# A change to a kernel

A Trainium2 kernel in raw Bass. Each change is traced through the code before it is run; then its result is given, and at the end why.

## The inputs

From the reference program:

~~~python
D_MODEL = 1024
BATCH = 1
SEQ = 512
DEPTH = 1
CHUNK = 64
N_ATTN_HEADS = 8
HEAD_DIM = 64
ATTN_WIDTH = N_ATTN_HEADS * HEAD_DIM
CONV_GROUPS = 8
CONV_WIDTH_CH = 512
CONV_K = 3
Q_BLOCK = 128
FFN_HIDDEN = int(math.ceil(8 * D_MODEL / 3 / 256) * 256)
RMS_EPS = 1e-6
_COLS = [ATTN_WIDTH, ATTN_WIDTH, ATTN_WIDTH, N_ATTN_HEADS,
         CONV_WIDTH_CH, CONV_WIDTH_CH, CONV_WIDTH_CH,
         D_MODEL, D_MODEL]
IN_COLS = sum(_COLS)
_SPLITS = list(np.cumsum(_COLS)[:-1])
N_MIXERS = 2
EXPAND = 2
BRANCH = EXPAND * D_MODEL
EPS = 1e-6
DA_HEAD = 64
DA_HEADS = BRANCH // (2 * DA_HEAD)
DA_VDIM = 2 * DA_HEAD
S5_GROUP = 16
S5_GROUPS = BRANCH // S5_GROUP
S5_STATE = 64
S5_CHUNK = 128
DT_MIN = 1e-3
DT_MAX = 1e-1
_drawn_inputs = setup_inputs
def setup_inputs(seed=0):
    out = dict(first_inputs(seed))
    for name, value in second_inputs(seed + 1).items():
        if name != "x":
            out[name + "_2"] = value
    return out
def setup_inputs(seed=0):
    import zlib
    import numpy as np
    out = dict(_drawn_inputs(seed))
    spreads = {}
    factors = {'l0_norm_g_2': 5.251,
     'l0_q_norm_g_2': 8.0,
     'l0_k_norm_g_2': 8.0,
     'l0_lam_q1_2': 8.0,
     'l0_lam_k1_2': 8.0,
     'l0_lam_q2_2': 38.344,
     'l0_lam_k2_2': 30.376,
     'l0_head_norm_g_2': 25.613}
    for name, (base, spread) in spreads.items():
        noise = np.random.default_rng([zlib.crc32(name.encode()), seed]).standard_normal(out[name].shape)
        drawn = base * np.exp(spread * noise) if base else spread * noise
        out[name] = __import__('jax').numpy.asarray(drawn.astype(out[name].dtype))
    for name, factor in factors.items():
        out[name] = (out[name] * factor).astype(out[name].dtype)
    return out
~~~

## The kernel

This version passes the check below. Parts that the changes do not touch are left out, as marked.

~~~python
from contextlib import ExitStack
import concourse.bass as bass
from concourse import mybir
F32 = mybir.dt.float32
F32R = mybir.dt.float32r
ACT = mybir.ActivationFunctionType
ALU = mybir.AluOpType
AX_X = mybir.AxisListType.X
P = 128
S = 512
D = 1024
TB = S // P
# ... lines 13 to 16 left out
EPS = 1e-6
MASKED = -1e37
H1 = 8
H2 = 16
LAM0 = 0.2
QSEG = [0, 128, 384, 768]
KSEG = [0, 512, 896, 1152]
CAUSAL = 1280
C_Q, C_K, C_V, C_F, C_GB, C_GC, C_HC, C_SC, C_SA = 0, 512, 1024, 1536, 1544, 2056, 2568, 3080, 4104
PJ, SB, TBK = [0, 1, 2, 3], [4, 5], [6, 7]
HI4 = SB + TBK
# ... lines 28 to 32 left out
LASTJ = 10
# ... lines 34 to 36 left out
    def wait_ge(self, sem, value):
        if value > self.seen.get(sem.name, 0):
            self.seen[sem.name] = value
            self.e.wait_ge(sem, value)
# ... lines 41 to 48 left out
        self.slot = None
        self.behind = None
        self.last = None
# ... lines 52 to 55 left out
def flat(t):
    return t.rearrange("p a b -> p (a b)")
# ... lines 58 to 89 left out
        self.dn = len(self.h)
# ... lines 91 to 95 left out
        self.at = len(self.h)
# ... lines 97 to 107 left out
        last = len(self.h) - 1
        self.ot, self.w2 = {}, {}
# ... lines 110 to 121 left out
        count = [0, 0, 0]
# ... lines 123 to 125 left out
    def add(self, nk, nc, parts, special=None):
# ... lines 127 to 134 left out
class Order:
    def __init__(self, W):
        self.W, self.steps, self.owners = W, [], []
        self.turns = 0
        self.spare = [SB[0], TBK[0], SB[1], TBK[1], PJ[3]]
        self.whole()
        self.at, self.mm, n = {}, {}, {}
# ... lines 142 to 151 left out
        count = [0, 0]
# ... lines 153 to 158 left out
    def put(self, *step):
        self.steps.append(step)
    def split(self, n, upto):
        if n >= len(self.W.h):
            return
        h = self.W.h[n]
        while h.cut < min(upto, h.nk):
            if h.cut == 0 and h.special is None:
                h.slot = len(self.owners) % 2
                h.behind = self.owners[-2] if len(self.owners) >= 2 else None
                self.owners.append(n)
            self.put("split", n, h.cut // h.step)
            h.cut = min(h.cut + h.step, h.nk)
    def unit(self, n, total, nkt, *name):
        h = self.W.h[n]
        for i0 in range(0, nkt, 2):
# ... lines 175 to 182 left out
    def finish(self, gen):
        for _ in gen:
            pass
    def advance(self, gen, n):
        for _ in range(n):
            next(gen, None)
    def merge(self, a, na, b, nb):
        live, due = True, 0
        for _ in a:
            due += nb
            while live and due >= na:
                due -= na
                live = next(b, b) is not b
        self.finish(b)
    def bank(self):
        self.turns += 1
        return self.spare[self.turns % len(self.spare)]
    def whole(self):
        W, put, finish, advance, merge = self.W, self.put, self.finish, self.advance, self.merge
# ... lines 202 to 209 left out
        for tb in range(TB):
# ... lines 211 to 222 left out
        advance(kproj, 2)
        put("ft")
        put("lam")
        advance(kproj, 8)
        put("cum")
# ... lines 228 to 234 stand in the diff
                for m in range(2):
                    if ("th", j, i, m) not in self.steps:
                        finish(self.gate(j, i, m))
            for m in range(2):
                for s in range(2):
                    finish(self.unit(W.gt + 3 * j + 2, 16, 4, "br", j, m, s))
                put("mg", j, m)
        for a in range(2):
            for tb in range(TB):
# ... lines 244 to 254 stand in the diff
        for c in range(2):
            for i, k0 in enumerate(W.dn_k[c][:6 - 2 * c]):
# ... lines 257 to 261 left out
                for tb in range(TB):
                    finish(self.unit(n, 4 * W.h[n].nk, W.h[n].nk, "dn", c, i, tb))
        self.waiting = []
        gen = self.proj2(0)
        self.block_end(1, W.dn + 10, gen, (2, 4))
        finish(gen)
# ... lines 268 to 286 stand in the diff
                yield from self.unit(2 + 2 * which + a, 16, 4, "qk", which, a, j)
                if a == 1:
                    self.put("qko", which, j)
                yield
    def conv_and_gates(self):
        n = self.W.cv
        for j in range(4):
            for a in range(2):
                for i in range(3):
                    yield from self.unit(n, 12, 4, "cv", j, a, i)
                    if a == 1:
                        self.put("cvo", j, i)
                    yield
                n += 1
        for i, m in ((0, 0), (0, 1), (1, 0)):
            yield from self.gate(0, i, m)
    def gate(self, j, i, m):
        yield from self.unit(self.W.gt + 3 * j + i, 16, 8, "gt", j, i, m)
        self.put("th", j, i, m)
        yield
    def attn1(self):
        put = self.put
        put("rb", 0, self.bank())
# ... lines 310 to 343 stand in the diff
        for tb in range(3):
            put("xr", blk, tb)
# ... lines 346 to 360 left out
    def gate_up(self):
        for p, a, t in [(p, a, t) for p in range(2) for t in range(4) for a in range(2)]:
            yield from self.unit(self.W.mix + a, 32, 4, "gu", p, a, t)
            if a == 1 and p == 1:
# ... lines 365 to 377 stand in the diff
                elif j < LASTJ:
                    self.put("wt", j + 1, p - 3)
                    self.put("ws", j + 1, p - 3)
# ... lines 381 to 394 stand in the diff
            order = [(i, tb) for tb in range(TB) for i in range(2)]
        else:
            order = [(i, tb) for i in range(2) for tb in range(TB)]
        for i, tb in order:
            yield from self.unit(n + i, 16, 4, "pj", g, 0, i, tb)
            if i == 1:
                if tb > 0:
                    self.put("qs", g, tb - 1)
                self.put("qn", g, tb)
                self.waiting.append((g, tb))
                if tb >= 2:
                    self.put("qt", *self.waiting.pop(0), self.bank())
            yield
        tail = 0
        for i in range(2):
            for tb in range(TB):
                yield from self.unit(n + 2 + i, 16, 4, "pj", g, 1, i, tb)
                if tail == 0:
                    self.put("qs", g, TB - 1)
                elif tail < 3:
                    self.put("qt", *self.waiting.pop(0), self.bank())
                tail += 1
# ... lines 417 to 450 stand in the diff
            yield
# ... lines 452 to 458 stand in the diff
            put("p2", h - 1, self.bank())
            self.og_wait.append(h - 1)
        if now:
            put("cb", h, 3)
        if last:
            yield
# ... lines 465 to 479 stand in the diff
    x1_v = x1_d.rearrange("(t p) d -> t p d", p=P)
    x2_v = x2_d.rearrange("(t p) d -> t p d", p=P)
    o_v = out[0].rearrange("(t p) d -> t p d", p=P)
    W = Weights(A, ot_v)
    H = W.h
    order = Order(W)
    STEPS, MM = order.steps, order.mm
    with ExitStack() as ctx:
        def sbuf(stack, name, shape, dt=F32):
            return stack.enter_context(nc.sbuf_tensor(name, shape, dt))
        def both(stack, name, shape):
            with ExitStack() as c:
                plain = sbuf(c, f"{name}_f", shape)
            return plain, sbuf(stack, name, shape, F32R)
        def sem(name):
            return ctx.enter_context(nc.semaphore(name))
        ps = [ctx.enter_context(nc.psum_tensor(f"ps{i}", [P, 512], F32)) for i in range(8)]
# ... lines 497 to 507 left out
        ones = sbuf(ctx, "ones", [P, 1])
# ... lines 509 to 537 left out
        with ExitStack() as c:
            sh = [sbuf(c, f"sh{i}", [P, 4, 256], F32R) for i in range(4)]
            sl = [both(c, f"sl{i}", [P, 4, 256]) for i in range(4)]
            ts = [sbuf(c, f"ts{i}", [P, 4, 256]) for i in range(3)]
        sl_f, sl = [t[0] for t in sl], [t[1] for t in sl]
# ... lines 543 to 547 left out
        att = ExitStack()
        px = [sbuf(att, f"px{i}", [P, CAUSAL]) for i in range(4)]
        ab = [sbuf(att, f"ab{i}", [P, S]) for i in range(2)]
        qkh, qkl = [None, None], [None, None]
# ... lines 552 to 558 stand in the diff
        og = sbuf(att, "og", [P, TB, P])
        oc = sbuf(att, "oc", [P, S])
        osq = sbuf(att, "osq", [P, S])
        v2h = [both(att, f"v2h{i}", [P, TB, 256]) for i in range(2)]
        v2l = [both(att, f"v2l{i}", [P, TB, 256]) for i in range(2)]
# ... lines 564 to 570 stand in the diff
        nm2, ls2, rl2 = (sbuf(att, n, [P, 16]) for n in ("nm2", "ls2", "rl2"))
        rq = sbuf(att, "rq", [P, 3, 8])
        hn = sbuf(att, "hn", [P, 8])
        att.close()
        special = {
            "ya": (flat(yah[:, :, :]), flat(yal[:, :, :])), "ya2": (flat(yah[:, :, :]), flat(yal[:, :, :])),
            "k": (flat(kh[:, :, :]), flat(kl[:, :, :])), "q": (flat(qh[:, :, :]), flat(ql[:, :, :])),
            "gu0": (flat(guh[:, 0:4, :]), flat(gul[:, 0:4, :])), "gu4": (flat(guh[:, 4:8, :]), flat(gul[:, 4:8, :])),
# ... lines 579 to 585 stand in the diff
            "ot0": ("mm", H[W.at + 30].done), "ot1": ("mm", H[W.at + 31].done), "ot2": ("s2", QK_USED(6)),
        }
        def wide(n):
            h = H[n]
            return special[h.special] if h.special else (whi[h.slot][:, :], wlo[h.slot][:, :])
# ... lines 591 to 599 left out
        def OTH(k):
            return (hth[:, k, :] if k < 8 else qkh[0][:, k - 8, :] if k < 12 else
                    (x12[0][0][:], x12[0][1][:], qkh[1][:, 0, :], qkh[1][:, 1, :])[k - 12])
        def OTL(k):
            return (htl[:, k, :] if k < 8 else qkl[0][:, k - 8, :] if k < 12 else
                    (x12[1][0][:], x12[1][1][:], qkl[1][:, 0, :], qkl[1][:, 1, :])[k - 12])
        mm, hi, lod, lop = sem("mm"), sem("hi"), sem("lo_dve"), sem("lo_pool")
# ... lines 607 to 629 left out
        af_p, s_d, s_hi, s_lo = (sem(n) for n in ("af_p", "s_d", "s_hi", "s_lo"))
        t_p, blk_hi, blk_lo = (sem(n) for n in ("t_p", "blk_hi", "blk_lo"))
        snap_a, sg0_a, sg1_a, comb_d = (sem(n) for n in ("snap_a", "sg0_a", "sg1_a", "comb_d"))
        qsq_a, qss_d, qpow_p, qn_d, qt_pe, qk2_hi, qk2_lo = (
            sem(n) for n in ("qsq_a", "qss_d", "qpow_p", "qn_d", "qt_pe", "qk2_hi", "qk2_lo"))
        vz_a, vz_d = sem("vz_a"), sem("vz_d")
        ab_p, s2_pe, max2_d, exp2_a, rec2_d, p1_a, pn2_d, t2_pe, pt2_hi, pt2_lo, p2_pe, oc_a = (
            sem(n) for n in ("ab_p", "s2_pe", "max2_d", "exp2_a", "rec2_d", "p1_a", "pn2_d", "t2_pe", "pt2_hi", "pt2_lo",
                             "p2_pe", "oc_a"))
        ss_pe, hvar_d, hpow_p, og_p, to_pe, ot_d2, ot_hi, ot_lo, yo_d = (
            sem(n) for n in ("ss_pe", "hvar_d", "hpow_p", "og_p", "to_pe", "ot_d2", "ot_hi", "ot_lo", "yo_d"))
# ... lines 641 to 703 left out
        def _(e):
            pe = Once(e)
            free = {}
            def claim(b):
                for s, v in free.pop(b, ()):
                    pe.wait_ge(s, v)
            def three(n, o, c0, nat, xh, xl, kx, tok, first, last, kts, i0):
                h = H[n]
                wh, wl = wide(n)
                for kt in kts[i0:i0 + 2]:
                    pe.wait_ge(lop if h.pool else lod, order.lo[n, kt // h.step])
                    a, z = first and kt == kts[0], last and kt == kts[-1]
                    k, base = kx + kt - kts[0], kt * h.nc + c0
                    ah, al = xh(k)[:, tok], xl(k)[:, tok]
                    if nat:
                        cs = slice(base, base + min(512, h.nc))
                        e.matmul(o, ah, wh[:, cs], start=a, stop=False)
                        e.matmul(o, al, wh[:, cs], start=False, stop=False)
                        m = e.matmul(o, ah, wl[:, cs], start=False, stop=z)
                    else:
                        cs = slice(base, base + P)
                        e.matmul(o, wh[:, cs], ah, start=a, stop=False)
                        e.matmul(o, wh[:, cs], al, start=False, stop=False)
                        m = e.matmul(o, wl[:, cs], ah, start=False, stop=z)
                return m
            R4, R8 = range(4), range(8)
            EVERY = slice(0, S)
            for s in STEPS:
# ... lines 732 to 905 left out
                elif kind == "gp":
# ... lines 907 to 920 left out
                    for kt in (2 * (q % 2), 2 * (q % 2) + 1):
                        cs = slice(256 * kt + P * fb, 256 * kt + P * fb + P)
# ... lines 923 to 939 left out
                elif kind == "dn":
                    c, i, tb, i0 = a
# ... lines 942 to 950 left out
                elif kind == "pj":
                    g, vz, i, tb, i0 = a
# ... lines 953 to 955 left out
                    three(W.at + 4 * g + 2 * vz + i, ps[PJ[tb]][:, :], 0, True, HTH, HTL, 4 * i,
                          slice(P * tb, P * tb + P), i == 0, i == 1, R4, i0).then_inc(mm, 1)
                    free[PJ[tb]] = ([(vz_d, 2 * (4 * g + tb) + 2)] if vz else
                                    [(qsq_a, 4 * g + tb + 1), (qn_d, 4 * g + tb + 1)])
                elif kind == "qt":
                    g, tb, b = a
                    claim(b)
                    pe.wait_ge(qn_d, 4 * g + tb + 1)
                    for i in range(4):
                        m = e.transpose(ps[b][:, P * i:P * i + P], qn[tb % 3][:, P * i:P * i + P], ident[:])
# ... lines 966 to 987 stand in the diff
                    for qb in range(kb, TB):
                        pe.wait_ge(pn2_d, 4 * h + qb + 1)
                        m = e.transpose(ps[b][:, P * (qb - kb):P * (qb - kb) + P],
                                        px[2 * (h % 2)][:, QSEG[qb] + P * kb:QSEG[qb] + P * kb + P], ident[:])
                    m.then_inc(t2_pe, 1)
                    free[b] = [(pt2_lo, 4 * h + kb + 1)]
                elif kind == "p2":
# ... lines 995 to 1003 left out
                        e.matmul(o, vlo, pth2[:, ks], start=False, stop=False)
                        m = e.matmul(o, vhi, ptl2[:, ks], start=False, stop=kb == TB - 1)
# ... lines 1006 to 1019 stand in the diff
                    pe.wait_ge(og_p, h + 1)
                    for qb in range(TB):
                        m = e.transpose(ps[b][:, P * qb:P * qb + P], og[:, qb, :], ident[:])
                    m.then_inc(to_pe, 1)
# ... lines 1024 to 1039 stand in the diff
            def copy(out, in_, **how):
                return e.activation(out, in_, ACT.Copy, **how)
            e.dma_start(gpre[:], row_bc(A["norm_mix_pre"][0], D)).then_inc(gpre_in, 16)
# ... lines 1043 to 1045 left out
            e.activation(st[:, 62:63], neghalf[:, 0:1], ACT.Exp).then_inc(warm_a, 1)
            for s in STEPS:
                kind, a = s[0], s[1:]
                if kind == "split":
                    n, c = a
                    h, cs = H[n], chunk(n, c)
# ... lines 1052 to 1130 left out
                elif kind == "dv":
                    j, ev = a
                    for h in (2 * j, 2 * j + 1):
                        for qb in QBS1[ev]:
                            sl, c = sx[h % 2][:, QSEG[qb]:QSEG[qb] + P * (qb + 1)], 4 * (h % 2) + qb
# ... lines 1136 to 1150 left out
                elif kind == "th":
# ... lines 1152 to 1157 left out
                    e.activation(sx[i][:, 512 * m2:512 * m2 + 512], ps[PJ[2 * i + m2]][:, :], ACT.Tanh,
                                 scale=0.5).then_inc(tanh_a, 1)
# ... lines 1160 to 1165 left out
                elif kind == "bsq":
                    blk, = a
                    E = ends[blk]
                    for tb in range(TB):
                        act.wait_ge(mm, E["m0"](tb))
                        act.wait_ge(bsq_a, BSQ(blk, tb, 0) - 1)
                        e.activation(E["junk"], ps[PJ[tb]][:, :], ACT.Square,
                                     accum_out=st_at(8 * tb + 2)).then_inc(bsq_a, 1)
# ... lines 1174 to 1186 left out
                elif kind == "ch":
# ... lines 1188 to 1191 left out
                    e.activation(E["junk"], ps[HI4[tb]][:, :], ACT.Square, accum_out=st_at(o + 1)).then_inc(bsq_a, 1)
                    act.wait_ge(res_d, RES(blk, tb))
                    e.activation(E["tms"][tb % 3], E["xs"][tb], ACT.Square, accum_out=st_at(8 * tb)).then_inc(bsq_a, 1)
                    e.dma_start(E["dst"][tb], E["xs"][tb]).then_inc(x_out[tb], 16)
                elif kind == "guo":
# ... lines 1197 to 1199 left out
                    act.wait_ge(ht_lo, HT_ALL(1))
                    act.wait_ge(mm, MIX_DONE)
# ... lines 1202 to 1211 stand in the diff
                        n = W.mix + 2 * j + int(BLOCKS[p][1]) - 1
                        act.wait_ge(raw_in[n % 3], H[n].landed)
# ... lines 1214 to 1220 left out
                    copy(four(slot_of(j, p)[0]), block_of(j, p)).then_inc(blk_hi, 1)
# ... lines 1222 to 1258 left out
                elif kind == "qt":
# ... lines 1260 to 1267 left out
                    for i in range(2):
                        copy(qkh[g % 2][:, 2 * i:2 * i + 2, P * tb:P * tb + P], bv[:, 2 * i:2 * i + 2, :],
                             scale=gh[:, 2 + i:3 + i]).then_inc(qk2_hi, 1)
                elif kind == "vz":
                    g, tb = a
                    act.wait_ge(mm, MM["pj", g, 1, 1, tb, 2])
# ... lines 1274 to 1279 left out
                            act.wait_ge(x_out[q], 32)
                        act.wait_ge(mm, AT1_DONE)
# ... lines 1282 to 1294 stand in the diff
                    p1 = px[2 * (h % 2) + 1][:, QSEG[qb]:QSEG[qb] + P * (qb + 1)]
                    act.wait_ge(rec2_d, 2 * (4 * h + qb) + 2)
                    copy(p1, p1, scale=rl2[:, c + 1:c + 2]).then_inc(p1_a, 1)
                elif kind == "t2":
                    h, kb, b = a
                    n = S - P * kb
                    act.wait_ge(t2_pe, 4 * h + kb + 1)
                    act.wait_ge(p2_pe, h)
                    act.wait_ge(mm, AT1_DONE)
                    copy(pth2[:, KSEG[kb]:KSEG[kb] + n], ps[b][:, 0:n]).then_inc(pt2_hi, 1)
                elif kind == "p2":
# ... lines 1306 to 1309 left out
                    copy(oc[:], ps[b][:, :]).then_inc(oc_a, 1)
                    e.activation(osq[:], ps[b][:, :], ACT.Square).then_inc(oc_a, 1)
                elif kind == "to":
# ... lines 1313 to 1316 left out
                    else:
                        if h >= 14:
                            act.wait_ge(s2_pe, QK_USED(7))
                        else:
                            act.wait_ge(qt_pe, 32)
                        copy(OTH(h), ots[h % 2][:]).then_inc(ot_hi, 1)
                elif kind == "xb":
                    for tb in range(TB):
# ... lines 1325 to 1331 stand in the diff
                        e.dma_start(xo[tb], x2_v[tb]).then_inc(xo_in[tb], 16)
        @block.vector
        def _(e):
            dve = Once(e)
            def lower(out, src, hi_part):
                return e.tensor_tensor(out, src, hi_part.bitcast(F32), ALU.subtract)
            def lower_scaled(out, src, scale, hi_part):
                return e.scalar_tensor_tensor(out, src, scale, hi_part.bitcast(F32), ALU.mult, ALU.subtract)
            def times_gain(blk, tb, i):
                E = ends[blk]
                cs = slice(512 * i, 512 * i + 512)
# ... lines 1343 to 1361 left out
            for s in STEPS:
                kind, a = s[0], s[1:]
                if kind == "split" and not H[a[0]].pool:
                    n, c = a
                    cs = chunk(n, c)
# ... lines 1367 to 1377 left out
                elif kind == "ht":
                    blk, tb = a
                    for i in range(2):
                        b = ([SB, TBK][i][tb % 2], [PJ, HI4][i][tb])[blk > 0]
                        dve.wait_ge(ht_hi, 8 * blk + 2 * tb + i + 1)
                        at = (slice(0, P), slice(4 * i, 4 * i + 4), slice(P * tb, P * tb + P))
# ... lines 1384 to 1486 left out
                elif kind == "tu":
                    h, kb, b = a
                    n = S - P * kb
                    cs = slice(KSEG[kb], KSEG[kb] + n)
# ... lines 1491 to 1538 left out
                elif kind == "guo":
                    t, = a
                    if t >= 2:
                        dve.wait_ge(mm, MM["gu", 1, 1, t, 2])
                        dve.wait_ge(silu_a, t - 1)
                        e.tensor_tensor(gu[:, t - 2, :], tf[t - 2][:, 0:512], ps[SB[t - 2]][:, :],
                                        ALU.mult).then_inc(gm_d, 1)
                elif kind == "hs":
                    dve.wait_ge(af_p, 1)
                    for t in range(2):
# ... lines 1549 to 1551 left out
                        e.tensor_tensor(sl_f[2][:, :, tok], sl_f[0][:, :, tok], a21, ALU.subtract).then_inc(s_d, 1)
                    for t in range(2):
                        a22 = ps[HI4[2 + t]][:, :].rearrange("p (k t) -> p k t", k=4)
                        tok = slice(P * t, P * t + P)
                        dve.wait_ge(s_d, t + 1)
                        e.tensor_tensor(sl_f[1][:, :, tok], a22, sl_f[2][:, :, tok], ALU.subtract).then_inc(s_d, 1)
                    dve.wait_ge(s_d, 4)
# ... lines 1559 to 1568 stand in the diff
                    dve.wait_ge(blk_hi, BLOCK(j, p) + 1)
                    lower(four(wl), block_of(j, p), four(wh)).then_inc(blk_lo, 1)
# ... lines 1571 to 1610 left out
                elif kind == "qs":
                    g, tb = a
                    k = 4 * g + tb
                    rb = rq[:, tb % 3, :].rearrange("p (a d) -> p a d", d=1).to_broadcast([P, 8, 64])
                    dve.wait_ge(qpow_p, k + 1)
                    dve.wait_ge(qt_pe, max(0, 4 * g + (0, -2, -1, 1)[tb]))
                    e.tensor_tensor(qn[tb % 3][:].rearrange("p (a d) -> p a d", d=64),
                                    ps[PJ[tb]][:, :].rearrange("p (a d) -> p a d", d=64), rb, ALU.mult).then_inc(qn_d, 1)
                elif kind == "qt":
# ... lines 1620 to 1622 left out
                    for i in range(2):
                        at = (slice(0, P), slice(2 * i, 2 * i + 2), slice(P * tb, P * tb + P))
                        lower_scaled(qkl[g % 2][at], bv[:, 2 * i:2 * i + 2, :], gh[:, 2 + i:3 + i],
                                     qkh[g % 2][at]).then_inc(qk2_lo, 1)
                elif kind == "vz":
                    g, tb = a
                    k, z = 4 * g + tb, zs[g % 2][:, tb, :]
                    dve.wait_ge(vz_a, 2 * k + 2)
# ... lines 1631 to 1652 stand in the diff
                    cs = slice(QSEG[qb], QSEG[qb] + P * (qb + 1))
                    p0, p1 = px[2 * (h % 2)][:, cs], px[2 * (h % 2) + 1][:, cs]
                    dve.wait_ge(exp2_a, 2 * k + 2)
                    e.reciprocal(rl2[:, c:c + 2], ls2[:, c:c + 2]).then_inc(rec2_d, 1)
                    dve.wait_ge(rec2_d, 2 * k + 1)
                    dve.wait_ge(lam_d, 5)
                    e.tensor_scalar(rl2[:, c + 1:c + 2], rl2[:, c + 1:c + 2], lam[:, 5:6], None,
                                    ALU.mult).then_inc(rec2_d, 1)
                    dve.wait_ge(p1_a, k + 1)
                    e.scalar_tensor_tensor(p0, p0, rl2[:, c:c + 1], p1, ALU.mult, ALU.add).then_inc(pn2_d, 1)
                elif kind == "t2":
                    h, kb, b = a
                    n = S - P * kb
                    cs = slice(KSEG[kb], KSEG[kb] + n)
# ... lines 1667 to 1676 stand in the diff
                    dve.wait_ge(oc_a, 2 * h + 1)
                    if 2 <= h < 14:
# ... lines 1679 to 1681 left out
                    e.scalar_tensor_tensor(ots[h % 2][:], oc[:], gh[:, 1:2], ps[b][:, :], ALU.mult,
                                           ALU.mult).then_inc(ot_d2, 1)
                    if h >= 12:
# ... lines 1685 to 1695 stand in the diff
            def power(t, n):
                return e.tensor_tensor(t, t, neghalf[:, 0:n], ALU.pow)
# ... lines 1698 to 1701 left out
            e.memset(ones[:], 1.0).then_inc(ones_made, 1)
# ... lines 1703 to 1716 left out
            for s in STEPS:
                kind, a = s[0], s[1:]
                if kind == "split" and H[a[0]].pool:
                    n, c = a
                    cs = chunk(n, c)
# ... lines 1722 to 1766 left out
                elif kind == "ab":
# ... lines 1768 to 1773 left out
                    if h >= 2:
                        pool.wait_ge(max2_d, 8 * (h - 1))
# ... lines 1776 to 1782 stand in the diff
                    e.tensor_tensor(hn[:, 4:8], hn[:, 0:4], neghalf[:, 0:4], ALU.pow).then_inc(hpow_p, 1)
                    pool.wait_ge(hpow_p, h + 1)
                    pool.wait_ge(vz_d, 8 * (h // 2) + 8)
                    e.tensor_tensor(og[:], zs[(h // 2) % 2][:, :, P * (h % 2):P * (h % 2) + P], rb,
                                    ALU.mult).then_inc(og_p, 1)
        @block.sync
        def _(e):
            sp = Once(e)
# ... lines 1791 to 1811 left out
            e.dma_start(wfr[:].rearrange("p (k n) -> p k n", n=H1),
                        kview(A["w_in"][0], 0, 8, C_F, H1)).then_inc(small_in, 16)
            e.dma_start(bfb[:], row_bc(A["b_f"][0], H1)).then_inc(small_in, 16)
# ... lines 1815 to 1823 left out
            e.dma_start(gh[:, 0:1], A["l0_head_norm_g_2"].rearrange("(p a) -> p a", a=1)).then_inc(small_in, 16)
            for n in range(3, len(H)):
# ... lines 1826 to 1836 stand in the diff
                sp.wait_ge(x_out[t], 32)
            for t in range(2):
                sp.wait_ge(ot_out[t], 16 * 6)
# ... lines 1840 to 1859 left out
~~~

## The check

Each version is built for the chip and then run in the instruction-level simulator with its race detector on. The run must end, and the outputs must be finite and agree with the reference within bounds. A version can fail by a data race, a semaphore race, a deadlock, NaN or inf, wrong values, a read of memory that it has not written, or a refusal by the build. The simulator fills memory that was never written with NaN and refuses most reads of bytes that still belong to an earlier tile.

## Change 1, to the kernel above

~~~diff
--- before.py
+++ after.py
@@ -228,7 +228,7 @@
         finish(kproj)
         put("gains1")
         put("pad")
-        merge(self.conv_and_gates(), 60, self.attn1(), 2 + 4 * (2 + 10) + 4 * 5 - 2)
+        merge(self.conv_and_gates(), 60, self.attn1(), 2 + 4 * 15)
         self.spare.pop()
         for j in range(4):
             for i in range(2):
@@ -244,11 +244,13 @@
                 finish(self.unit(W.wo + a, 16, 4, "wo", a, tb))
         ffn = self.gate_up()
         self.block_end(0, W.wo + 2, ffn, (4, 8))
+        put("ws", 1, 0)
         put("hs")
         for i in range(3):
             put("wt", 1, i)
-        put("ws", 1, 0)
+        put("hl", 2, 0)
         put("ws", 1, 1)
+        put("hl", 1, 1)
         advance(ffn, 48)
         put("gains2")
         finish(ffn)
@@ -268,19 +270,10 @@
         put("ab", 0)
         self.og_wait = []
         for g in range(7):
-            merge(self.proj2(g + 1), 32, self.slots(2 * g, 2 * g + 2), 20)
-        gen = self.slots(14, 17)
-        advance(gen, 2)
-        merge(self.w2_first(), 24, gen, 24)
-        put("xb")
-        self.spare = [TBK[1]]
-        finish(self.w2_units(1, 0, [0]))
-        self.gate2()
-        finish(self.w2_units(1, 0, [1]))
-        put("to", 15, self.bank())
-        finish(self.w2_units(1, 0, [2, 3]))
-        for c, k in ((1, 1), (1, 2), (0, 3), (1, 3)):
-            finish(self.w2_units(c, k))
+            merge(self.proj2(g + 1), 32, self.slots(2 * g, 2 * g + 2), 18)
+        merge(self.w2_first(), 48, self.last_heads(), 36)
+        for c in range(2):
+            finish(self.w2_units(c, 3))
     def qk(self, which):
         for a in range(2):
             for j in range(4):
@@ -310,34 +303,27 @@
         yield
         put("rb", 1, self.bank())
         yield
-        for j in range(H1 // 2 + 1):
-            now, last = j < H1 // 2, j >= 1
-            if last:
-                for _ in range(2):
-                    yield
-                for h in (2 * j - 2, 2 * j - 1):
-                    for kb in range(TB):
-                        put("tu", h, kb, self.bank())
+        for j in range(H1 // 2):
+            for ev in range(3):
+                put("sc", j, ev, self.bank(), self.bank())
+                if ev:
+                    put("dv", j, ev - 1)
+                yield
+            for h in (2 * j + 2, 2 * j + 3):
+                if h < H1:
+                    put("rb", h, self.bank())
+                if h % 2 == 0:
+                    put("dv", j, 2)
+                yield
+            for _ in range(4):
+                yield
+            for h in (2 * j, 2 * j + 1):
+                for kb in range(TB):
+                    put("tu", h, kb, self.bank())
+                    if kb % 2:
                         yield
-                        if kb == 0 and h % 2:
-                            put("pv", h - 1, self.bank())
-                            yield
-                put("pv", 2 * j - 1, self.bank())
                 yield
-            if now:
-                for ev in range(3):
-                    put("sc", j, ev, self.bank(), self.bank())
-                    if ev:
-                        put("dv", j, ev - 1)
-                    yield
-                for h in (2 * j + 2, 2 * j + 3):
-                    if h < H1:
-                        put("rb", h, self.bank())
-                        if h % 2 == 0:
-                            put("dv", j, 2)
-                        yield
-                if j + 1 == H1 // 2:
-                    put("dv", j, 2)
+                put("pv", h, self.bank())
     def block_end(self, blk, nA, after, ahead):
         put = self.put
         put("bsq", blk)
@@ -365,13 +351,17 @@
                 self.put("guo", t)
             yield
         self.put("ws", 1, 2)
+        self.put("hl", 0, 2)
         self.put("ws", 1, 3)
+        self.put("hl", 3, 3)
         self.put("wt", 1, 3)
         for j in range(1, LASTJ + 1):
             for p in range(7):
                 for q in range(4):
                     self.put("gp", j, p, q)
                     yield
+                if j == LASTJ and p == 6:
+                    self.split(self.W.dn, 4)
                 self.put("gx", j, p)
                 if p < 3:
                     self.put("ws", j, p + 4)
@@ -381,14 +371,10 @@
                 elif p == 3:
                     self.owners[-1] = ("gp", j, 4, 3)
                     self.owners.append(("gp", j, 6, 3))
+                    self.put("gs", 16)
                 elif p == 4:
-                    self.put("gs", 16)
-                    self.split(self.W.dn, 1)
-                elif p == 5:
                     self.put("gs", 18)
-                    self.split(self.W.dn, 3)
-                else:
-                    self.split(self.W.dn, 4)
+                    self.split(self.W.dn, 2)
     def proj2(self, g):
         n = self.W.at + 4 * g
         if g == 0:
@@ -417,34 +403,34 @@
                 if i == 1:
                     self.put("vz", g, tb)
                 yield
-    def gate2(self):
+    def gate2(self, b=None):
         if self.og_wait:
-            self.put("ga", self.og_wait.pop(), self.bank())
+            self.put("ga", self.og_wait.pop(), self.bank() if b is None else b, 0 if b is None else 384)
     def slot(self, h):
         put = self.put
         now, last, out = h < H2, 1 <= h <= H2, 2 <= h
+        b = None
         if now:
-            put("s2", h, 0, self.bank(), self.bank())
+            b = self.bank()
+            put("s2", h, 0, b, self.bank())
             yield
-        self.gate2()
+        self.gate2(b)
         if last:
             put("t2", h - 1, 0, self.bank())
             yield
         if now:
-            put("s2", h, 1, self.bank(), self.bank())
             put("cb", h, 0)
             if h + 1 < H2:
                 put("ab", h + 1)
-            yield
         if last:
             put("t2", h - 1, 1, self.bank())
             yield
+        if now:
+            put("s2", h, 1, self.bank(), self.bank())
+            put("cb", h, 1)
+            yield
         if out:
             put("to", h - 2, self.bank())
-            yield
-        if now:
-            put("s2", h, 2, self.bank(), self.bank())
-            put("cb", h, 1)
             yield
         if last:
             put("t2", h - 1, 2, self.bank())
@@ -452,7 +438,7 @@
             put("t2", h - 1, 3, self.bank())
             yield
         if now:
-            put("s2", h, 3, self.bank(), self.bank())
+            put("s2", h, 2, self.bank(), self.bank())
             put("cb", h, 2)
             yield
         if last:
@@ -465,15 +451,28 @@
     def slots(self, a, b):
         for h in range(a, b):
             yield from self.slot(h)
-    def w2_units(self, c, k, tbs=range(TB)):
-        for tb in tbs:
+    def last_heads(self):
+        yield from self.slot(14)
+        self.put("xb")
+        yield from self.slot(15)
+        yield from self.slot(16)
+        yield
+        yield
+        self.gate2()
+        for _ in range(3):
+            yield
+        self.put("to", 15, self.bank())
+        yield
+    def w2_units(self, c, k):
+        for tb in range(TB):
             yield from self.unit(self.W.w2[c, k], 16, 4, "w2", c, k, tb)
-            if k == 3:
-                self.put("yo", c, tb)
+            if k >= 2:
+                self.put("yo", c, k, tb)
             yield
     def w2_first(self):
-        for k in range(3):
-            yield from self.w2_units(0, k)
+        for c in range(2):
+            for k in range(3):
+                yield from self.w2_units(c, k)
 def build(nc, A, out, x1_d, x2_d, ot_d):
     ot_v = ot_d.rearrange("(h p) s -> h p s", p=P)
     x_v = A["x"][0].rearrange("(t p) d -> t p d", p=P)
@@ -552,7 +551,10 @@
         qkh[0] = sbuf(att, "qkh0", [P, 4, S], F32R)
         qkl[0] = sbuf(att, "qkl0", [P, 4, S], F32R)
         sq2 = [both(att, f"sq2{i}", [P, S]) for i in range(3)]
-        qn = [both(att, f"qn{i}", [P, S]) for i in range(3)]
+        qn = [both(att, "qn0", [P, S])]
+        with ExitStack() as c:
+            xo3 = sbuf(c, "xo3", [P, D])
+        qn += [both(att, f"qn{i}", [P, S]) for i in (1, 2)]
         pth2 = sbuf(att, "pth2", [P, CAUSAL], F32R)
         ptl2 = sbuf(att, "ptl2", [P, CAUSAL], F32R)
         ots = [sbuf(att, f"ots{i}", [P, S]) for i in range(2)]
@@ -564,7 +566,7 @@
         zs = [sbuf(att, f"zs{i}", [P, TB, 256]) for i in range(2)]
         qkh[1] = sbuf(att, "qkh1", [P, 4, S], F32R)
         qkl[1] = sbuf(att, "qkl1", [P, 4, S], F32R)
-        xo = [flat(v2h[0][0][:, :, :]), flat(v2l[0][0][:, :, :]), flat(zs[0][:, :, :]), px[0][:, 0:D]]
+        xo = [flat(v2h[0][0][:, :, :]), flat(v2l[0][0][:, :, :]), flat(zs[0][:, :, :]), xo3[:, :]]
         x12 = [sq2[0][1], sq2[2][1]], [sq2[1][1], qn[0][1]]
         sq2, qn = [t[0] for t in sq2], [t[0] for t in qn]
         v2h, v2l = [t[1] for t in v2h], [t[1] for t in v2l]
@@ -579,7 +581,8 @@
             "ot0": (flat(hth[:, 0:4, :]), flat(htl[:, 0:4, :])), "ot1": (flat(hth[:, 4:8, :]), flat(htl[:, 4:8, :])),
             "ot2": (flat(qkh[0][:, :, :]), flat(qkl[0][:, :, :])),
         }
-        QK_USED = lambda g: 16 * g + 16
+        QK_USED = lambda g: 12 * g + 12
+        QBS = [(0, 1), (2,), (3,)]
         behind_special = {
             "ya": None, "k": None, "q": ("mm", H[W.wo - 1].done), "ya2": ("mm", H[W.wo - 1].done),
             "gu0": ("mm", H[W.dn + 7].done), "gu4": ("mm", H[W.dn + 8].done),
@@ -966,22 +969,25 @@
                     m.then_inc(qt_pe, 1)
                     free[b] = [(qk2_lo, 2 * (4 * g + tb) + 2)]
                 elif kind == "s2":
-                    h, qb, b0, b1 = a
-                    g, hh, n = h // 2, h % 2, P * (qb + 1)
-                    qs, i2 = slice(P * qb, n), g % 2
+                    h, ev, b0, b1 = a
+                    g, hh = h // 2, h % 2
+                    i2 = g % 2
                     pe.wait_ge(qk2_lo, 8 * g + 8)
                     claim(b0)
                     claim(b1)
-                    for i in range(3):
-                        for m in range(2):
-                            r, o = slice(64 * m, 64 * m + 64), ps[(b0, b1)[m]][:, 0:n]
-                            left = (qkl if i == 2 else qkh)[i2][r, hh, qs]
-                            right = (qkl if i == 1 else qkh)[i2][r, 2 + hh, 0:n]
-                            mark = e.matmul(o, left, right, start=i == 0, stop=i == 2)
-                            if i == 2:
-                                mark.then_inc(s2_pe, 1)
+                    for qb in QBS[ev]:
+                        n = P * (qb + 1)
+                        c, qs = P if qb == 1 else 0, slice(P * qb, n)
+                        for i in range(3):
+                            for m in range(2):
+                                r, o = slice(64 * m, 64 * m + 64), ps[(b0, b1)[m]][:, c:c + n]
+                                left = (qkl if i == 2 else qkh)[i2][r, hh, qs]
+                                right = (qkl if i == 1 else qkh)[i2][r, 2 + hh, 0:n]
+                                mark = e.matmul(o, left, right, start=i == 0, stop=i == 2)
+                                if i == 2 and qb == QBS[ev][-1]:
+                                    mark.then_inc(s2_pe, 1)
                     for m in range(2):
-                        free[(b0, b1)[m]] = [(max2_d, 8 * h + 2 * qb + m + 1)]
+                        free[(b0, b1)[m]] = [(max2_d, 8 * h + 2 * QBS[ev][-1] + m + 1)]
                 elif kind == "t2":
                     h, kb, b = a
                     claim(b)
@@ -1006,14 +1012,15 @@
                     m.then_inc(p2_pe, 1)
                     free[b] = [(oc_a, 2 * h + 2)]
                 elif kind == "ga":
-                    h, b = a
-                    claim(b)
+                    h, b, c = a
+                    if c == 0:
+                        claim(b)
                     pe.wait_ge(oc_a, 2 * h + 2)
                     pe.wait_ge(ones_made, 1)
                     for qb in range(TB):
-                        m = e.matmul(ps[b][:, qb:qb + 1], osq[:, P * qb:P * qb + P], ones[:, 0:1], start=True, stop=True)
+                        m = e.matmul(ps[b][:, c + qb:c + qb + 1], osq[:, P * qb:P * qb + P], ones[:, 0:1], start=True, stop=True)
                     m.then_inc(ss_pe, 1)
-                    free[b] = [(hvar_d, h + 1)]
+                    free[b] = (free[b] if c else []) + [(hvar_d, h + 1)]
                 elif kind == "to":
                     h, b = a
                     claim(b)
@@ -1024,16 +1031,18 @@
                     free[b] = [(ot_d2, h + 1)]
                 elif kind == "w2":
                     c, k, tb, i0 = a
-                    b = (PJ, HI4)[c][tb]
+                    b = (PJ, HI4)[c][tb] if k == 3 else PJ[tb]
                     if i0 == 0:
                         if k < 3:
                             pe.wait_ge(lop, order.lo[W.ot[k], 3])
                         else:
                             pe.wait_ge(ot_lo, 4)
-                        if k == 0:
+                        if k in (0, 3):
                             claim(b)
-                    three(W.w2[c, k], ps[b][:, :], 0, True, OTH, OTL, 4 * k, slice(P * tb, P * tb + P), k == 0, k == 3,
-                          R4, i0).then_inc(mm, 1)
+                    three(W.w2[c, k], ps[b][:, :], 0, True, OTH, OTL, 4 * k, slice(P * tb, P * tb + P), k in (0, 3),
+                          k >= 2, R4, i0).then_inc(mm, 1)
+                    if k == 2:
+                        free[b] = [(yo_d, 4 * c + tb + 1)]
         @block.scalar
         def _(e):
             act = Once(e)
@@ -1202,10 +1211,10 @@
                     if t < 2:
                         act.wait_ge(mm, MM["gu", 1, 1, t, 2])
                         e.activation(tf[t][:, 0:512], ps[[PJ[0], PJ[1]][t]][:, :], ACT.Silu).then_inc(silu_a, 1)
-                elif kind == "hs":
-                    for to, count in ((2, 2), (1, 4), (0, 5), (3, 6)):
-                        act.wait_ge(s_d, count)
-                        copy(sh[to][:, :, :], sl_f[to][:, :, :]).then_inc(s_hi, 1)
+                elif kind == "hl":
+                    to, i = a
+                    act.wait_ge(s_d, (2, 4, 5, 6)[i])
+                    copy(sh[to][:, :, :], sl_f[to][:, :, :]).then_inc(s_hi, 1)
                 elif kind == "ws":
                     j, p = a
                     if BLOCKS[p][0] == "B":
@@ -1282,13 +1291,14 @@
                     copy(v2h[g % 2][:, tb, :], ps[PJ[tb]][:, 0:256]).then_inc(vz_a, 1)
                     e.activation(zs[g % 2][:, tb, :], ps[PJ[tb]][:, 256:512], ACT.Tanh, scale=0.5).then_inc(vz_a, 1)
                 elif kind == "s2":
-                    h, qb, b0, b1 = a
-                    for m in range(2):
-                        sl = px[2 * (h % 2) + m][:, QSEG[qb]:QSEG[qb] + P * (qb + 1)]
-                        c = 8 * (h % 2) + 2 * qb + m
-                        act.wait_ge(max2_d, 8 * h + 2 * qb + m + 1)
-                        e.activation(sl, sl, ACT.Exp, bias=nm2[:, c:c + 1], scale=-1.0,
-                                     accum_out=ls2[:, c:c + 1]).then_inc(exp2_a, 1)
+                    h, ev, b0, b1 = a
+                    for qb in QBS[ev]:
+                        for m in range(2):
+                            sl = px[2 * (h % 2) + m][:, QSEG[qb]:QSEG[qb] + P * (qb + 1)]
+                            c = 8 * (h % 2) + 2 * qb + m
+                            act.wait_ge(max2_d, 8 * h + 2 * qb + m + 1)
+                            e.activation(sl, sl, ACT.Exp, bias=nm2[:, c:c + 1], scale=-1.0,
+                                         accum_out=ls2[:, c:c + 1]).then_inc(exp2_a, 1)
                 elif kind == "cb":
                     h, qb = a
                     c = 8 * (h % 2) + 2 * qb
@@ -1325,7 +1335,7 @@
                         for q in range(TB):
                             act.wait_ge(x_out[q], 32)
                         if tb == 3:
-                            act.wait_ge(t2_pe, 4 * 14 + 4)
+                            act.wait_ge(qt_pe, 32)
                         else:
                             act.wait_ge(p2_pe, 14)
                             act.wait_ge(og_p, 14)
@@ -1559,10 +1569,11 @@
                     e.tensor_tensor(sl_f[0][:, :, :], sl_f[1][:, :, :], sl_f[0][:, :, :], ALU.add).then_inc(s_d, 1)
                     dve.wait_ge(af_p, 2)
                     e.tensor_tensor(sl_f[3][:, :, :], sl_f[3][:, :, :], sl_f[1][:, :, :], ALU.subtract).then_inc(s_d, 1)
-                    for i, to in enumerate((2, 1, 0, 3)):
-                        dve.wait_ge(s_hi, i + 1)
-                        dve.wait_ge(s_d, 6)
-                        lower(sl[to][:, :, :], sl_f[to][:, :, :], sh[to][:, :, :]).then_inc(s_lo, 1)
+                elif kind == "hl":
+                    to, i = a
+                    dve.wait_ge(s_hi, i + 1)
+                    dve.wait_ge(s_d, 6)
+                    lower(sl[to][:, :, :], sl_f[to][:, :, :], sh[to][:, :, :]).then_inc(s_lo, 1)
                 elif kind == "ws":
                     j, p = a
                     wh, wl = slot_of(j, p)
@@ -1631,22 +1642,23 @@
                     lower(v2l[g % 2][:, tb, :], ps[PJ[tb]][:, 0:256], v2h[g % 2][:, tb, :]).then_inc(vz_d, 1)
                     e.scalar_tensor_tensor(z, z, 1.0, ps[PJ[tb]][:, 256:512], ALU.add, ALU.mult).then_inc(vz_d, 1)
                 elif kind == "s2":
-                    h, qb, b0, b1 = a
-                    n = P * (qb + 1)
-                    cs = slice(QSEG[qb], QSEG[qb] + n)
-                    for m in range(2):
-                        c = 8 * (h % 2) + 2 * qb + m
-                        dve.wait_ge(s2_pe, 8 * h + 2 * qb + m + 1)
-                        dve.wait_ge(ab_p, h + 1)
-                        if h >= 2:
-                            if m == 0:
-                                dve.wait_ge(t2_pe, 4 * h - 4)
-                            else:
-                                dve.wait_ge(pn2_d, 4 * h - 4)
-                        e.tensor_tensor_reduce(
-                            out=px[2 * (h % 2) + m][:, cs], in0=ps[(b0, b1)[m]][:, 0:n],
-                            in1=ab[h % 2][:, 384 - P * qb:S], scale=-1.0, scalar=3e38, op0=ALU.add, op1=ALU.min,
-                            accum_out=nm2[:, c:c + 1]).then_inc(max2_d, 1)
+                    h, ev, b0, b1 = a
+                    for qb in QBS[ev]:
+                        n = P * (qb + 1)
+                        cs, at = slice(QSEG[qb], QSEG[qb] + n), P if qb == 1 else 0
+                        for m in range(2):
+                            c = 8 * (h % 2) + 2 * qb + m
+                            dve.wait_ge(s2_pe, 6 * h + 2 * ev + m + 1)
+                            dve.wait_ge(ab_p, h + 1)
+                            if h >= 2:
+                                if m == 0:
+                                    dve.wait_ge(t2_pe, 4 * h - 4)
+                                else:
+                                    dve.wait_ge(pn2_d, 4 * h - 4)
+                            e.tensor_tensor_reduce(
+                                out=px[2 * (h % 2) + m][:, cs], in0=ps[(b0, b1)[m]][:, at:at + n],
+                                in1=ab[h % 2][:, 384 - P * qb:S], scale=-1.0, scalar=3e38, op0=ALU.add, op1=ALU.min,
+                                accum_out=nm2[:, c:c + 1]).then_inc(max2_d, 1)
                 elif kind == "cb":
                     h, qb = a
                     k, c = 4 * h + qb, 8 * (h % 2) + 2 * qb
@@ -1667,10 +1679,10 @@
                     dve.wait_ge(pt2_hi, 4 * h + kb + 1)
                     lower(ptl2[:, cs], ps[b][:, 0:n], pth2[:, cs]).then_inc(pt2_lo, 1)
                 elif kind == "ga":
-                    h, b = a
+                    h, b, c = a
                     dve.wait_ge(ss_pe, h + 1)
                     dve.wait_ge(to_pe, h)
-                    e.tensor_scalar(hn[:, 0:4], ps[b][:, 0:4], 1.0 / P, EPS, ALU.mult, ALU.add).then_inc(hvar_d, 1)
+                    e.tensor_scalar(hn[:, 0:4], ps[b][:, c:c + 4], 1.0 / P, EPS, ALU.mult, ALU.add).then_inc(hvar_d, 1)
                 elif kind == "to":
                     h, b = a
                     dve.wait_ge(to_pe, h + 1)
@@ -1685,11 +1697,14 @@
                         dve.wait_ge(ot_hi, h - 11)
                         lower(OTL(h), ots[h % 2][:], OTH(h)).then_inc(ot_lo, 1)
                 elif kind == "yo":
-                    c, tb = a
+                    c, k, tb = a
                     cs = slice(512 * c, 512 * c + 512)
-                    dve.wait_ge(mm, MM["w2", c, 3, tb, 2])
+                    dve.wait_ge(mm, MM["w2", c, k, tb, 2])
                     dve.wait_ge(xo_in[tb], 16)
-                    e.tensor_tensor(xo[tb][:, cs], xo[tb][:, cs], ps[(PJ, HI4)[c][tb]][:, :], ALU.add).then_inc(yo_d, 1)
+                    if k == 3:
+                        dve.wait_ge(yo_d, 4 * c + tb + 1)
+                    e.tensor_tensor(xo[tb][:, cs], xo[tb][:, cs], ps[((PJ, HI4)[c] if k == 3 else PJ)[tb]][:, :],
+                                    ALU.add).then_inc(yo_d, 1)
         @block.gpsimd
         def _(e):
             pool = Once(e)
@@ -1776,7 +1791,7 @@
                     e.tensor_scalar(ab[h % 2][:], tab[:], float(2.0 ** (-8.0 * (h + 1) / H2)), None,
                                     ALU.mult).then_inc(ab_p, 1)
                 elif kind == "ga":
-                    h, b = a
+                    h, b, c = a
                     rb = hn[:, 4:8].rearrange("p (a d) -> p a d", d=1).to_broadcast([P, TB, P])
                     pool.wait_ge(hvar_d, h + 1)
                     pool.wait_ge(to_pe, h)
@@ -1826,11 +1841,11 @@
                 load(n)
             sent = 0
             for s in STEPS:
-                if s[0] == "yo":
-                    _, c, tb = s
+                if s[0] == "yo" and s[2] == 3:
+                    _, c, _, tb = s
                     cs = slice(512 * c, 512 * c + 512)
                     sent += 1
-                    sp.wait_ge(yo_d, sent)
+                    sp.wait_ge(yo_d, 8 + sent)
                     e.dma_start(o_v[tb][:, cs], xo[tb][:, cs]).then_inc(y_out, 16)
             sp.wait_ge(y_out, 16 * sent)
             for t in range(TB):
~~~

### Trace

1. The hunks, in order.
- `merge(..., 2 + 4 * 15)`: new step count for `attn1`.
- `ws 1 0` moves ahead of `hs`; `hl` steps are added (`sh`, `sl`, `s_hi`, `s_lo`).
- `slots` count 20 → 18; the tail becomes `last_heads` merged with `w2_first`.
- `attn1` loop reordered (`sc`, `rb`, `dv`, `tu`, `pv`).
- `hl 0 2`, `hl 3 3`; `gs` and `split(W.dn, ...)` move.
- `gate2(b)`: `ga` goes into the bank of `s2` at column 384; `slot` has three `s2` events.
- `last_heads`, early `xb`, `yo` at `k >= 2`.
- `xo3` lies over `qn1`, `qn2`.
- `QK_USED = 12g + 12`, `QBS`.
- TensorE `s2`, `ga`, `w2`: banks, `s2_pe`, `free`, `yo_d`.
- ScalarE `hl`, `s2`, `xb` (`qt_pe` 32).
- VectorE `hl`, `s2`, `ga`, `yo`; GpSimd `ga` unpacks three values.
- Stores wait for `yo_d` 8 + `sent`.

2. `attn1`. One `j` yields 3 + 2 + 4 + 2 × 3 = 15 times, so the total is 2 + 60 as written. For `j` = 3, `h` = 8 still puts `dv 3 2`, because `h % 2 == 0` now stands outside `h < H1`. `pv 2j` moves ahead of `tu 2j+1, 0`. The `tu` and `pv` handlers are left out.

3. `hs` and `hl`. VectorE raises `s_d` to 2 (`sl_f[2]`), 4 (`sl_f[1]`), 5 (`sl_f[0]`) and 6 (`sl_f[3]`). The `hl` steps come as (2,0), (1,1), (0,2), (3,3), and ScalarE waits `(2, 4, 5, 6)[i]`, which matches. Each `lower` waits `s_hi` i+1 and `s_d` 6, so it cannot overwrite `sl_f[1]` before its readers in `hs` finish. The waits of `gp`, `ws` and `gs` are left out. The first `split(W.dn, 2)` still sees `owners[-2] = ("gp", j, 4, 3)`.

4. `s2` counts. An event increments `s2_pe` twice, at `i == 2` of its last `qb`: 6 per head, 12 per group, 96 in all, and `QK_USED(7)` = 96. VectorE waits `6h + 2ev + m + 1`. For `h` = 0, `ev` = 0, `m` = 0 that is 1, raised by the last matmul into `b0`, which is the `qb` = 1 one. The Trainium skill, TensorE: Matmul & The Clock Gate, states that matmuls complete in program order, so the `qb` = 0 group is covered too. Columns are 0:128 and 128:384. `max2_d` stays at 8 per head, and `free` holds 8h + 2·1 + m + 1 for event 0, the last read of each bank. `cb h 0` needs `exp2_a` 8h + 2, raised in event 0. A full slot yields 9 times, two slots 18.

5. `ga` in the bank of `s2`. `p2 0` is put in slot 1, so slot 2 is the first with a non-empty `og_wait`: `("s2", 2, 0, b, b1)`, then `("ga", 0, b, 384)`. On TensorE:
`if c == 0: claim(b)` is skipped, since `c` = 384;
`pe.wait_ge(oc_a, 2 * h + 2)` asks for 2, raised by ScalarE in `p2 0` of slot 1;
`pe.wait_ge(ones_made, 1)` is long met;
four matmuls then write `ps[b][:, 384:388]` on 128 partitions.
On VectorE, `s2` waits `s2_pe` 13, `ab_p` 3 and `t2_pe` 4, then `tensor_tensor_reduce` reads `ps[b][:, 0:128]` and later `ps[b][:, 128:384]`, raising `max2_d` to 17 and 19.
Is the write ordered with those reads? `free[b] = [(max2_d, 19)]` is the wait that would do it, and `free[b] = (free[b] if c else []) + [...]` only carries it forward to the next `claim`. `oc_a` 2 comes from a step before these reads. In the other direction VectorE waits `ss_pe` only in its own `ga` step, after both reads.

6. Can the interleaved projection order them? In `merge(proj2(2), 32, slots(2, 4), 18)`, `due` reaches 36 after two yields (`s2` is put), then 22, then 40 (`ga` is put). About one `pj` unit lies between them. The printed release of `PJ[tb]` at that point is `vz_d` of the group before, put ahead of this `s2`. The `lod`/`lop` wait depends on `unit`, whose body is left out. No printed line orders the pair, and the same pair recurs in slots 3 to 15.
The Trainium skill, PSUM — Partial Sum Buffer, states that a TensorE write and a VectorE read in one bank and quadrant collide even at disjoint columns, and that PSUM must be guarded by bank rather than by address. The old `ga` had its own bank and its `claim`; this one is a bank conflict. Its `start=True` clears the bank's bits only after both `s2` groups have closed, so the values are not disturbed by that.

7. `free[b]` lookup. `spare` holds four banks after the `pop`. `b` and `b1` take two, and a `qt` in between takes a third, so `b` is not popped before `ga` reads the entry. Slot 16 passes `b = None` and gets a claimed bank with `c` = 0.

8. `xo3`. It is 4096 bytes over `qn1` and `qn2`, 2048 each, with no growth in space. Its first access is the DMA of `xb`, behind `act.wait_ge(qt_pe, 32)`, the last transpose that reads `qn`. `yo` reads it behind `xo_in[3]` 16. `x12` uses `qn[0]`, which lies outside.

9. Early `xb`. `xo[0..2]` alias `v2h[0]`, `v2l[0]` and `zs[0]`, last used by head 13, and the waits `p2_pe` 14 and `og_p` 14 cover them. However, `og_p` 14 comes from `ga 13`, which is put in slot 15, after `xb`. With 48 against 36, `xb` is put at step 14 of `w2_first` (504 ≥ 480) and `ga 13` at step 15 (540 ≥ 528). ScalarE stands at `xb` until GpSimd finishes `ga 13`. VectorE's `s2 15 0` needs `pn2_d` 56 and `t2_pe` 56, both earlier. A `split` put in step 15 would make VectorE or GpSimd wait for ScalarE and close a cycle; whether `unit` puts one there is left out.

10. `w2` and `yo`. For `c` = 0, `k` = 0..2 accumulate in `PJ[tb]`, and `yo` raises `yo_d` to 1..4. For `c` = 1, `claim` waits `yo_d` tb + 1, and `yo` raises 5..8. At `k` = 3, `c` = 0 claims `PJ[tb]` behind 5..8 and `c` = 1 claims `HI4[tb]`, both with `first` true. The second add waits `yo_d` 4c + tb + 1, its own first add. The stores wait 9..16, in the order of the `k` = 3 steps.

11. Weighing. The counts of steps 2 to 4, 8 and 10 agree, and nothing printed points to a refusal by the build. The pair of step 5 is unordered by every printed line, first in slot 2 and again in thirteen later slots. The possible cycle of step 9 rests on unseen lines and would be met later. The forecast is a data race: the `ga` matmuls write bank `b` while VectorE may still be reading the scores there.

Verdict before the run: it fails with a data race (chance of passing: 10 in 100).

### Result

The version failed with a data race.

~~~text
PsumBankConflict: PSUM bank conflict (core 0): DVE READ(ps5) and the earlier PE WRITE(ps5) both use PSUM bank 5, partitions 0-31, and nothing orders them: the earlier instruction is PE instruction #4719 and engine DVE is only synchronized with PE instructions through #4702.
Prior Instruction I-5308 :  PE Matmult out=[dt.float32@ps5_set+387:[[512, 128], [1, 1]]] in=[dt.float32@ones_set:[[1, 128], [1, 1]], dt.float32@osq_set+384:[[512, 128], [1, 128]]] start_tensor_calc=True stop_tensor_calc=True tile_size=(128, 128) tile_position=(0, 0)  update:S[ss_pe]++1
Current Instruction I-11818 : DVE TENSOR_TENSOR_REDUCE_ADD_MIN wait:S[t2_pe]>=4 out=[dt.float32@px0_set:[[1280, 128], [1, 128]], dt.float32@nm2_set:[[16, 128], [1, 1]]] in=[dt.float32@ps5_set:[[512, 128], [1, 128]], dt.float32@ab0_set+384:[[512, 128], [1, 128]], 300000000000000000000000000000000000000, -1] isa_opcode=174 verify=True op_name=TENSOR_TENSOR_REDUCE_ADD_MIN rd1_en=True subdim=0 shape=CustomDveShape.TTSS imm2=0.0 row=2 perf_max=0 stateful=False 
~~~

## Trying a fix

Step 5 found it: in slot 2 `ga 0` writes `ps5_set+387` (384 + `qb` 3), while the `h` = 2, `m` = 0 `tensor_tensor_reduce`, waiting `t2_pe` 4, reads `ps5`. TensorE must wait for the bank's `max2_d` entry before `ga`; `claim(b)` supplies it for every slot.

~~~diff
--- before.py
+++ after.py
@@ -1014,6 +1014,5 @@
                 elif kind == "ga":
                     h, b, c = a
-                    if c == 0:
-                        claim(b)
+                    claim(b)
                     pe.wait_ge(oc_a, 2 * h + 2)
                     pe.wait_ge(ones_made, 1)
@@ -1021,5 +1020,5 @@
                         m = e.matmul(ps[b][:, c + qb:c + qb + 1], osq[:, P * qb:P * qb + P], ones[:, 0:1], start=True, stop=True)
                     m.then_inc(ss_pe, 1)
-                    free[b] = (free[b] if c else []) + [(hvar_d, h + 1)]
+                    free[b] = [(hvar_d, h + 1)]
                 elif kind == "to":
                     h, b = a
~~~

In slot 2 the claim waits `max2_d` 19, after both reads of event 0, and the later `hvar_d` release covers the bank. The `s2` step precedes `ga` on VectorE and needs only earlier work, so the wait adds no cycle. Since `claim` pops the entry, the second edit avoids a missing key. The remaining risk is a fault hidden later, above all the possible `xb` cycle of step 9. Chance of passing: 80 in 100.

The patched version passed the check.

The patched version passed, so the bank conflict is gone, and the `xb` cycle feared in step 9 did not stop the run; it was not run on a chip. The patch cures the fault: `claim(b)` waits for the last read of event 0, the order that the bank needs. It gives up the overlap of those reads with `ga` and with the TensorE work queued behind it, and keeps the shared bank and column 384.

## Why change 1 failed

The rule comes from the Trainium skill, PSUM — Partial Sum Buffer: a TensorE write and a VectorE read in one bank and quadrant collide even at disjoint columns, so the order must be kept per bank and quadrant, not per address. Before the change `ga` took a bank of its own through `claim(b)`, which waited for that bank's last reader.

On a chip an overlap would raise `PSUM_COLLISION` and can corrupt the scores read; not run.

The trace in hindsight. Step 5 decided it, with the skipped `claim(b)` and the entry that is only carried forward; step 6 supplied the bank rule, and the message confirms both.

Steps 2 and 3 left the `tu`, `pv`, `gp`, `ws` and `gs` waits unseen, step 6 rested on the left-out body of `unit`, and step 9 could not see whether `unit` puts a `split` in step 15. The message settles step 6: nothing unseen orders the pair. The cycle suspected in step 9 did not occur: the patched version leaves `xb` and the order of the steps as they were, and it ran to its end in the simulator.

To carry over. When a change places a matmul output in spare columns of a PSUM bank that another engine accesses in the same quadrant, check that waits order the write with each of those accesses, since disjoint columns in one bank and quadrant still collide. A release wait that is carried forward to the next claim does not order the present write.
